# A change to a kernel

A Trainium2 kernel in Tile. Each change is traced through the code before it is run; then its result is given, and at the end why.

## The inputs

From the reference program:

~~~python
D_MODEL = 1024
BATCH = 1
SEQ = 1024
DEPTH = 1
CHUNK = 64
N_MIXERS = 3
N_LAYERS_A = len(range(0, DEPTH, N_MIXERS))
N_LAYERS_B = len(range(1, DEPTH, N_MIXERS))
N_LAYERS_C = len(range(2, DEPTH, N_MIXERS))
RMS_EPS = 1e-6
D_FF = 4 * D_MODEL
CONV_W = 4
GDN_DK = 128
GDN_DV = 128
GDN_HEADS = D_MODEL // GDN_DK
GDN_QK = GDN_HEADS * GDN_DK
GDN_V = GDN_HEADS * GDN_DV
GDN_CONV_CH = 2 * GDN_QK + GDN_V
GDN_IN = GDN_CONV_CH + GDN_V + 2 * GDN_HEADS
S5_GROUP = 16
S5_GROUPS = D_MODEL // S5_GROUP
S5_STATE = 64
M2_INNER = 2 * D_MODEL
M2_HEAD_DIM = 64
M2_HEADS = M2_INNER // M2_HEAD_DIM
M2_GROUPS = 8
M2_HPG = M2_HEADS // M2_GROUPS
M2_STATE = 128
M2_BC = M2_GROUPS * M2_STATE
M2_CONV_CH = M2_INNER + 2 * M2_BC
M2_IN = M2_INNER + M2_CONV_CH + M2_HEADS
kernel_name = "hybrid_gdn_s5_ssd_trunk"
~~~

The reference program's inputs, by name, type and shape:

~~~text
x: float32 [1, 1024, 1024]
norm_mix_g: float32 [1, 1024]
norm_mlp_g: float32 [1, 1024]
mlp_w1: float32 [1, 1024, 4096]
mlp_w2: float32 [1, 4096, 1024]
gdn_w_in: float32 [1, 1024, 4112]
gdn_conv_w: float32 [1, 4, 3072]
gdn_a_log: float32 [1, 8]
gdn_dt_bias: float32 [1, 8]
gdn_o_norm_g: float32 [1, 128]
gdn_w_out: float32 [1, 1024, 1024]
s5_w_in: float32 [0, 1024, 1024]
s5_lam_re: float32 [0, 64, 64]
s5_lam_im: float32 [0, 64, 64]
s5_log_dt: float32 [0, 64]
s5_b_re: float32 [0, 64, 64, 16]
s5_b_im: float32 [0, 64, 64, 16]
s5_c_re: float32 [0, 64, 16, 64]
s5_c_im: float32 [0, 64, 16, 64]
s5_d: float32 [0, 1024]
s5_w_out: float32 [0, 1024, 2048]
m2_w_in: float32 [0, 1024, 6176]
m2_conv_w: float32 [0, 4, 4096]
m2_conv_b: float32 [0, 4096]
m2_dt_bias: float32 [0, 32]
m2_a_log: float32 [0, 32]
m2_d: float32 [0, 32]
m2_norm_g: float32 [0, 2048]
m2_w_out: float32 [0, 2048, 1024]
final_norm_g: float32 [1024]
~~~

## The kernel

This version passes the check below. Lines that stand in the diff are not repeated here, as marked.

~~~python
from contextlib import ExitStack
import concourse.bass as bass
import concourse.tile as tile
from concourse import mybir
from concourse.masks import make_identity
from concourse._compat import with_exitstack
F32 = mybir.dt.float32
F32R = mybir.dt.float32r
AF = mybir.ActivationFunctionType
ALU = mybir.AluOpType
P = 128
T = 1024
D = 1024
KT = D // P
NT = T // P
H = 8
# ... lines 17 to 22 stand in the diff
    tc: tile.TileContext,
    x, g_mix, g_mlp, w1, w2, w_in, conv_w, a_log, dt_bias, g_o, w_out, g_fin,
    out,
):
    nc = tc.nc
    MUL, ADD, SUB = ALU.mult, ALU.add, ALU.subtract
    x = x[0]
    out = out[0]
    w_in = w_in[0]
    w_out = w_out[0]
# ... lines 33 to 39 stand in the diff
    def ps_gemm(name):
        return ps.tile([P, T], F32, tag="gemm", name=name, bufs=2)
    def ps_tp(name):
        return ps.tile([P, 512], F32, tag="tp", name=name, bufs=2)
    ident = const.tile([P, P], F32, tag="ident", name="ident")
# ... lines 45 to 51 stand in the diff
    gm = const.tile([P, H, NT], F32, tag="gm", name="gm")
    grow_d = dram.tile([H, T], F32, tag="grow_d", name="grow_d")
    def rsqrt_pool(dst, src, n):
        nc.gpsimd.tensor_tensor(out=dst, in0=src, in1=mhalf[:, :n], op=ALU.pow)
    def split(h_ap, l_ap, src, eng):
        if eng == "act":
            nc.scalar.copy(h_ap, src)
        elif eng == "pool":
            nc.gpsimd.tensor_scalar(out=h_ap, in0=src, scalar1=1.0, scalar2=1.0, op0=MUL, op1=MUL)
# ... lines 61 to 82 stand in the diff
        rsqrt_pool(ss[:, 1:2], ss[:, 0:1], 1)
        nc.vector.scalar_tensor_tensor(out=hs, in0=src, scalar=ss[:, 1:2], in1=g_bc, op0=MUL, op1=MUL)
        for q in range(2):
            tp = ps_tp(f"tpn_{name}_{q}")
            for j in range(4):
                kt = 4 * q + j
                nc.tensor.transpose(tp[:, j * P : j * P + P], hs[:, kt * P : kt * P + P], ident)
            dh = dstT[:, 0, 4 * q : 4 * q + 4, t * P : t * P + P]
            dl = dstT[:, 1, 4 * q : 4 * q + 4, t * P : t * P + P]
            tv = tp.rearrange("p (j m) -> p j m", m=P)
            nc.scalar.copy(dh, tv)
            nc.vector.tensor_tensor(out=dl, in0=tv, in1=dh.bitcast(F32), op=SUB)
# ... lines 95 to 112 stand in the diff
        nc.sync.dma_start(nea, a_log.partition_broadcast(P))
        nc.scalar.activation(nea, nea, AF.Exp)
        rab = sp.tile([P, KT, 16], F32, tag="rab", name="rab")
        nc.sync.dma_start(rab, w_in[:, 4096:4112].rearrange("(kt p) m -> p kt m", p=P))
        wab = sp.tile([P, KT, 32], F32R, tag="wab", name="wab")
        split(wab[:, :, 0:16], wab[:, :, 16:32], rab, "dve")
        pab = ps_gemm("pab")
        for half in range(2):
            o = pab[0:32, half * 512 : half * 512 + 512]
            for kt in range(KT):
                for hl in range(2):
                    nc.tensor.matmul(o, wab[:, kt, :], xT[:, hl, kt, half * 512 : half * 512 + 512],
                                     start=(kt == 0 and hl == 0), stop=(kt == KT - 1 and hl == 1))
        abT = sp.tile([32, T], F32, tag="abT", name="abT")
        nc.scalar.copy(abT, pab[0:32, :])
        tab = ps_tp("tab")
        for t in range(NT):
            nc.tensor.transpose(tab[:, t * 32 : t * 32 + 32], abT[:, t * P : t * P + P], ident[0:32, 0:32])
        ab2 = sp.tile([P, NT, 32], F32, tag="ab2", name="ab2")
        nc.scalar.copy(ab2.rearrange("p t c -> p (t c)"), tab[:, 0 : NT * 32])
        tt = sp.tile([P, NT, 16], F32, tag="tt", name="tt")
        nc.vector.tensor_tensor(out=tt, in0=ab2[:, :, 0:16], in1=ab2[:, :, 16:32], op=ADD)
        nc.vector.tensor_tensor(out=tt[:, :, 0:8], in0=tt[:, :, 0:8],
                                in1=dtb.unsqueeze(1).broadcast_to([P, NT, H]), op=ADD)
        nc.vector.tensor_scalar(out=tt[:, :, 8:16], in0=tt[:, :, 8:16], scalar1=-1.0, scalar2=0.0, op0=MUL, op1=ADD)
        ea = sp.tile([P, NT, 16], F32, tag="ea", name="ea")
        ua = sp.tile([P, NT, 16], F32, tag="ua", name="ua")
        la = sp.tile([P, NT, 16], F32, tag="la", name="la")
        ra = sp.tile([P, NT, 16], F32, tag="ra", name="ra")
        nc.vector.tensor_scalar(out=ea, in0=tt, scalar1=-1.0, scalar2=0.0, op0=MUL, op1=ADD)
        nc.vector.tensor_tensor(out=ea, in0=ea, in1=tt, op=ALU.max)
        nc.scalar.activation(ea, ea, AF.Exp, scale=-1.0)
        nc.vector.tensor_scalar(out=ua, in0=ea, scalar1=1.0, scalar2=0.0, op0=ADD, op1=ADD)
        nc.scalar.activation(la, ua, AF.Ln)
        nc.vector.scalar_tensor_tensor(out=ea, in0=ua, scalar=-1.0, in1=ea, op0=ADD, op1=SUB)
        nc.vector.reciprocal(ra, ua)
        nc.vector.tensor_tensor(out=ea, in0=ea, in1=ra, op=MUL)
        nc.vector.tensor_tensor(out=la, in0=la, in1=ea, op=SUB)
        nc.vector.scalar_tensor_tensor(out=la, in0=tt, scalar=0.0, in1=la, op0=ALU.max, op1=ADD)
        gg = sp.tile([P, H, NT], F32, tag="gg", name="gg")
        nc.vector.scalar_tensor_tensor(out=gg.rearrange("p h t -> p t h"), in0=la[:, :, 0:8], scalar=-1.0,
                                       in1=nea.unsqueeze(1).broadcast_to([P, NT, H]), op0=MUL, op1=MUL)
        up = sp.tile([P, P], F32, tag="up", name="up")
        nc.gpsimd.memset(up, 1.0)
        nc.gpsimd.affine_select(out=up, in_=up, pattern=[[1, P]], compare_op=ALU.is_ge, fill=0.0,
                                base=0, channel_multiplier=-1)
        nc.vector.tensor_scalar(out=up[0:64, :], in0=up[0:64, :], scalar1=-1.0, scalar2=0.0, op0=ADD, op1=ADD)
        lo = sp.tile([P, P], F32, tag="lo", name="lo")
        hi = sp.tile([P, P], F32, tag="hi", name="hi")
        nc.vector.memset(lo, 0.0)
        nc.vector.memset(hi, 0.0)
        nc.vector.memset(lo[0:64, :], 1.0)
        nc.vector.memset(hi[64:128, :], 1.0)
        pg = ps_tp("pg")
        gv = gg.rearrange("p h t -> p (h t)")
        for i, m in enumerate((up, lo, hi)):
            nc.tensor.matmul(pg[:, i * 64 : i * 64 + 64], m, gv, start=True, stop=True)
        gs = sp.tile([P, 3, 64], F32, tag="gs", name="gs")
        nc.vector.tensor_copy(gs.rearrange("p a b -> p (a b)"), pg[:, 0:192])
        nc.vector.tensor_copy(gm.rearrange("p h t -> p (h t)"), gs[:, 1])
        nc.vector.scalar_tensor_tensor(out=nb, in0=gs[:, 0].rearrange("p (h t) -> p h t", t=NT), scalar=-1.0,
                                       in1=la[:, :, 8:16].rearrange("p t h -> p h t"), op0=MUL, op1=SUB)
        nc.vector.tensor_tensor(out=kd.rearrange("p h t -> p (h t)"), in0=gs[:, 2],
                                in1=nb.rearrange("p h t -> p (h t)"), op=ADD)
        nc.scalar.activation(kd, kd, AF.Exp)
        nc.vector.tensor_tensor(out=cd.rearrange("p h t -> p (h t)"), in0=gs[:, 1], in1=gs[:, 2], op=ADD)
        nc.scalar.activation(cd, cd, AF.Exp)
        tg = ps_tp("tg")
        nc.tensor.transpose(tg[0:64, 0:P], gs[:, 0], ident)
        gT = sp.tile([64, P], F32, tag="gT", name="gT")
        nc.vector.tensor_copy(gT, tg[0:64, 0:P])
        nc.sync.dma_start(grow_d.rearrange("h (t i) -> (h t) i", i=P), gT)
    gdn = tc.tile_pool(name="gdn", bufs=1)
    gp = gdn.__enter__()
    def conv_silu(pt, ct, name):
        r = gp.tile([P, T], F32, tag="conv", name=f"conv_{name}", bufs=3)
        w = lambda i: pvec[:, i * 24 + ct : i * 24 + ct + 1]
        nc.scalar.activation(r, pt, AF.Copy, scale=w(3))
        for s in (1, 2, 3):
            nc.vector.scalar_tensor_tensor(out=r[:, s:], in0=pt[:, : T - s], scalar=w(3 - s), in1=r[:, s:],
                                           op0=MUL, op1=ADD)
        nc.scalar.activation(r, r, AF.Silu)
        return r
    def decay_rows(h, name):
        gbc = gp.tile([P, NT, P], F32, tag="gbc", name=f"gbc_{name}", bufs=1)
        nc.sync.dma_start(gbc.rearrange("p c i -> p (c i)"), grow_d[h].partition_broadcast(P))
        dm = gp.tile([P, NT, P], F32, tag="dm", name=f"dm_{name}", bufs=2)
        nc.gpsimd.affine_select(out=dm, in_=gbc, pattern=[[0, NT], [1, P]], compare_op=ALU.is_ge, fill=-1e30,
                                base=0, channel_multiplier=-1)
        for c in range(NT):
# ... lines 203 to 214 stand in the diff
            tp = ps_tp(f"tpk{h}_{q}")
            for j in range(4):
                c = 4 * q + j
                nc.tensor.transpose(tp[:, j * P : j * P + P], kc[:, c * P : c * P + P], ident)
            nc.scalar.copy(kn[:, 4 * q : 4 * q + 4, :].rearrange("p c d -> p (c d)"), tp)
        for c in range(NT):
            nc.scalar.activation(sq, kn[:, c, :], AF.Square, accum_out=ssk[:, 0, c : c + 1])
# ... lines 222 to 234 stand in the diff
                c = 4 * q + j
                nc.tensor.matmul(tp[:, j * P : j * P + P], kT[:, c, :], kT[:, c, :], start=True, stop=True)
            s = slice(4 * q, 4 * q + 4)
            nc.vector.tensor_tensor(out=X[:, s, :].rearrange("p c d -> p (c d)"), in0=tp,
                                    in1=dm[:, s, :].rearrange("p c d -> p (c d)"), op=MUL)
        nc.gpsimd.tensor_tensor(out=kn, in0=kn, in1=kd[:, h, :].unsqueeze(2).broadcast_to([P, NT, P]), op=MUL)
        return kT, kn, X
    def invert(p, Xs):
        ud = dram.tile([2, 4, NT, 32, 32], F32, tag="ud", name=f"ud{p}", bufs=2)
# ... lines 244 to 250 stand in the diff
                nc.sync.dma_start(ud[e, b].rearrange("c r i -> r c i"), Xs[e][r, :, r])
# ... lines 252 to 263 stand in the diff
            for b in range(4):
                r = slice(32 * b, 32 * b + 32)
                nc.sync.dma_start(X[r, :, r], wd[e, b].rearrange("c r i -> r c i"))
            Y = gp.tile([P, NT, 64], F32, tag="Y", name=f"Y{p}_{e}", bufs=1)
            nc.gpsimd.memset(Y[0:32, :, 32:64], 0.0)
            nc.vector.transpose(Y[0:32, :, 0:32], X[0:32, :, 0:32])
            nc.vector.transpose(Y[32:64, :, 32:64], X[32:64, :, 32:64])
            nc.vector.transpose(Y[64:96, :, 0:32], X[64:96, :, 64:96])
            p1 = ps_tp(f"p1_{p}_{e}").rearrange("p (c a) -> p c a", a=64)
            for c in range(NT):
                for q in range(2):
                    a, b = 64 * q, 64 * q + 32
                    nc.tensor.matmul(p1[b : b + 32, c, 0:32], X[a : a + 32, c, b : b + 32], Y[a : a + 32, c, 0:32],
                                     start=True, stop=True)
            s1 = gp.tile([P, NT, 32], F32, tag="s1", name=f"s1_{p}_{e}", bufs=1)
            for q in range(2):
                b = 64 * q + 32
                nc.scalar.copy(s1[b : b + 32], p1[b : b + 32, :, 0:32])
            p2 = ps_tp(f"p2_{p}_{e}").rearrange("p (c a) -> p c a", a=64)
            for c in range(NT):
                for q in range(2):
                    a, b = 64 * q, 64 * q + 32
                    nc.tensor.matmul(p2[a : a + 32, c, 0:32], s1[b : b + 32, c, :], X[b : b + 32, c, b : b + 32],
                                     start=True, stop=True)
            for q in range(2):
                a, b = 64 * q, 64 * q + 32
                nc.scalar.activation(X[a : a + 32, :, b : b + 32], p2[a : a + 32, :, 0:32], AF.Copy, scale=-1.0)
            nc.vector.transpose(Y[32:64, :, 0:32], X[0:32, :, 32:64])
            p3 = ps_tp(f"p3_{p}_{e}").rearrange("p (c a) -> p c a", a=64)
            for c in range(NT):
                nc.tensor.matmul(p3[64:128, c, :], X[0:64, c, 64:128], Y[0:64, c, :], start=True, stop=True)
            s3 = gp.tile([P, NT, 64], F32, tag="s3", name=f"s3_{p}_{e}", bufs=1)
            nc.scalar.copy(s3[64:128], p3[64:128])
            p4 = ps_tp(f"p4_{p}_{e}").rearrange("p (c a) -> p c a", a=64)
            for c in range(NT):
# ... lines 299 to 307 stand in the diff
        sq = gp.tile([P, P], F32, tag="sq", name=f"sqq{h}", bufs=1)
        for q in range(2):
            tp = ps_tp(f"tpq{h}_{q}")
            for j in range(4):
                c = 4 * q + j
                nc.tensor.transpose(tp[:, j * P : j * P + P], qc[:, c * P : c * P + P], ident)
            for j in range(4):
                c = 4 * q + j
                nc.scalar.activation(sq, tp[:, j * P : j * P + P], AF.Square, accum_out=ssq[:, c : c + 1])
        nc.vector.tensor_scalar(out=ssq, in0=ssq, scalar1=EPS, scalar2=EPS * P, op0=ADD, op1=MUL)
        for q in range(2):
            tp = ps_tp(f"tpqk{h}_{q}")
            for j in range(4):
                c = 4 * q + j
                nc.tensor.matmul(tp[:, j * P : j * P + P], kT[:, c, :], qc[:, c * P : c * P + P], start=True, stop=True)
            s = slice(4 * q, 4 * q + 4)
            nc.vector.tensor_tensor(out=A[:, s, :].rearrange("p c d -> p (c d)"), in0=tp,
                                    in1=A[:, s, :].rearrange("p c d -> p (c d)"), op=MUL)
        for c in range(NT):
            nc.scalar.activation(gbc[:, c, :], gbc[:, c, :], AF.Exp, bias=gm[:, h, c : c + 1])
        nc.vector.tensor_tensor(out=kT, in0=kT, in1=gbc, op=MUL)
        qv = qc.rearrange("p (c i) -> p c i", i=P)
# ... lines 330 to 338 stand in the diff
            tp = ps_tp(f"tpv{h}_{q}")
            for j in range(4):
                c = 4 * q + j
                nc.tensor.transpose(tp[:, j * P : j * P + P], vc[:, c * P : c * P + P], ident)
# ... lines 343 to 360 stand in the diff
                nc.tensor.matmul(ch[:, 0, :], kgT[:, c, :], S, start=True, stop=True)
                R = gp.tile([P, P], F32, tag="R", name=f"R{h}_{c}", bufs=2)
                nc.vector.tensor_tensor(out=R, in0=V[:, c, :], in1=ch[:, 0, :], op=SUB)
            nc.tensor.matmul(ch[:, 1, :], X[:, c, :], R, start=True, stop=True)
            y = gp.tile([P, P], F32, tag="y", name=f"y{h}_{c}", bufs=2)
            nc.scalar.copy(y, ch[:, 1, :])
            if c < NT - 1:
                nc.tensor.matmul(ch[:, 2, :], kdec[:, c, :], y, start=True, stop=True)
                Sn = gp.tile([P, P], F32, tag="S", name=f"S{h}_{c}", bufs=3)
                if c == 0:
                    nc.vector.tensor_copy(Sn, ch[:, 2, :])
                else:
                    nc.vector.scalar_tensor_tensor(out=Sn, in0=S, scalar=cd[:, h, c : c + 1], in1=ch[:, 2, :],
                                                   op0=MUL, op1=ADD)
            if c > 0:
                nc.tensor.matmul(po, qd[:, c, :], S, start=True, stop=False)
            nc.tensor.matmul(po, A[:, c, :], y, start=(c == 0), stop=True)
            if c < NT - 1:
                S = Sn
            j, q = c % 4, c // 4
            if j == 0:
                on = gp.tile([P, 4, P], F32, tag="on", name=f"on{h}_{q}", bufs=1)
                sso = gp.tile([P, 2, 4], F32, tag="sso", name=f"sso{h}_{q}", bufs=2)
            nc.scalar.copy(on[:, j, :], po)
            sq = gp.tile([P, P], F32, tag="sq", name=f"sqo{h}_{c}", bufs=1)
            nc.scalar.activation(sq, on[:, j, :], AF.Square, accum_out=sso[:, 0, j : j + 1])
            if j == 3:
                nc.vector.scalar_tensor_tensor(out=sso[:, 0], in0=sso[:, 0], scalar=1.0 / P,
                                               in1=ssq[:, 4 * q : 4 * q + 4], op0=MUL, op1=ADD)
                rsqrt_pool(sso[:, 1], sso[:, 0], 4)
                nc.vector.tensor_tensor(out=on, in0=on, in1=sso[:, 1].unsqueeze(2).broadcast_to([P, 4, P]), op=MUL)
                tp = ps_tp(f"tpo{h}_{q}")
                for i in range(4):
                    nc.tensor.transpose(tp[:, i * P : i * P + P], on[:, i, :], ident)
                nc.vector.scalar_tensor_tensor(
# ... lines 396 to 473 stand in the diff
                    acc = oT[:, t, :]
                    y = mp.tile([P, D], F32, tag="y", name=f"y{t}", bufs=2)
                    ss = mp.tile([P, 2], F32, tag="ssf", name=f"ssf{t}", bufs=2)
                    nc.scalar.activation(y, acc, AF.Square, accum_out=ss[:, 0:1])
                    nc.vector.tensor_scalar(out=ss[:, 0:1], in0=ss[:, 0:1], scalar1=1.0 / D, scalar2=EPS,
                                            op0=MUL, op1=ADD)
                    rsqrt_pool(ss[:, 1:2], ss[:, 0:1], 1)
                    nc.vector.scalar_tensor_tensor(out=y, in0=acc, scalar=ss[:, 1:2], in1=gx, op0=MUL, op1=MUL)
                    nc.sync.dma_start(out[t * P : t * P + P, :], y)
_INS = [
    ("x", None), ("norm_mix_g", 0), ("norm_mlp_g", 0), ("mlp_w1", None), ("mlp_w2", None), ("gdn_w_in", None),
    ("gdn_conv_w", 0), ("gdn_a_log", 0), ("gdn_dt_bias", 0), ("gdn_o_norm_g", 0), ("gdn_w_out", None),
    ("final_norm_g", None),
]
def kernel(**inputs):
    import numpy as _np
    import concourse.bacc as _bacc
    import concourse.tile as _tile
    from concourse import mybir as _mybir
    from concourse.bass_utils import run_bass_kernel_spmd as _run
    nc = _bacc.Bacc("TRN2", target_bir_lowering=False, num_devices=1, dynamic_dma_scratch_size=1024)
    arrays, args = {}, []
    for name, layer in _INS:
        a = _np.ascontiguousarray(inputs[name])
        arrays[f"in_{name}_dram"] = a
        ap = nc.dram_tensor(f"in_{name}_dram", a.shape, _mybir.dt.from_np(a.dtype), kind="ExternalInput").ap()
        args.append(ap if layer is None else ap[layer])
    o = nc.dram_tensor("out_0_dram", (1, T, D), _mybir.dt.float32, kind="ExternalOutput").ap()
    with _tile.TileContext(nc) as tc:
        trunk_kernel(tc, *args, o)
    r = _run(nc, [arrays], core_ids=[0])
    return r.results[0]["out_0_dram"]
~~~

## The check

Each version is built for the chip and then run in the instruction-level simulator with its race detector on. The run must end, and the outputs must be finite and agree with the reference within bounds. A version can fail by a data race, a semaphore race, a deadlock, NaN or inf, wrong values, a read of memory that it has not written, or a refusal by the build. The simulator fills memory that was never written with NaN and refuses most reads of bytes that still belong to an earlier tile. Tile gives a tile its slot at its first write; tiles of one tag take their slots in the order in which the code first writes them, while other ready work may be reordered; a deadlock over slots is found when the kernel is built.

## Change 1, to the kernel above

~~~diff
--- before.py
+++ after.py
@@ -17,6 +17,8 @@
 FF = 4096
 NF = FF // P
 EPS = 1e-6
+INV_ENG = lambda nc: nc.gpsimd
+NKK = 12
 @with_exitstack
 def trunk_kernel(
     ctx: ExitStack,
@@ -33,7 +35,7 @@
     w1 = w1[0]
     w2 = w2[0]
     const = ctx.enter_context(tc.tile_pool(name="const", bufs=1))
-    wpool = ctx.enter_context(tc.tile_pool(name="wpool", bufs=2))
+    wpool = ctx.enter_context(tc.tile_pool(name="wpool", bufs=1))
     big = ctx.enter_context(tc.tile_pool(name="big", bufs=1))
     ps = ctx.enter_context(tc.tile_pool(name="ps", bufs=1, space=bass.MemoryType.PSUM))
     dram = ctx.enter_context(tc.tile_pool(name="dram", bufs=1, space=bass.MemoryType.DRAM))
@@ -45,7 +47,7 @@
     make_identity(nc, ident)
     mhalf = const.tile([P, 8], F32, tag="mhalf", name="mhalf")
     nc.gpsimd.memset(mhalf, -0.5)
-    pvec = const.tile([P, 97], F32, tag="pvec", name="pvec")
+    pvec = const.tile([P, 105], F32, tag="pvec", name="pvec")
     nb = const.tile([P, H, NT], F32, tag="nb", name="nb")
     kd = const.tile([P, H, NT], F32, tag="kd", name="kd")
     cd = const.tile([P, H, NT], F32, tag="cd", name="cd")
@@ -61,22 +63,25 @@
         else:
             nc.vector.tensor_copy(h_ap, src)
         nc.vector.tensor_tensor(out=l_ap, in0=src, in1=h_ap.bitcast(F32), op=SUB)
+    def load_split(src, shape, name, eng, pool=None, tag="w", bufs=5):
+        pool = pool or wpool
+        lo = pool.tile(shape, F32R, tag=tag, name=f"wl_{name}", bufs=bufs)
+        nc.sync.dma_start(lo.bitcast(F32), src)
+        hi = pool.tile(shape, F32R, tag=tag, name=f"wh_{name}", bufs=bufs)
+        split(hi, lo, lo.bitcast(F32), eng)
+        return hi, lo
     def load_wtile(w, c0, name, eng):
-        raw = wpool.tile([P, KT, P], F32, tag="raw", name=f"raw_{name}")
-        nc.sync.dma_start(raw, w[:, c0 : c0 + P].rearrange("(kt p) m -> p kt m", p=P))
-        hl = wpool.tile([P, 2, KT, P], F32R, tag="whl", name=f"whl_{name}")
-        split(hl[:, 0], hl[:, 1], raw, eng)
-        return hl
-    def gemm_T(pt, hl, act):
+        return load_split(w[:, c0 : c0 + P].rearrange("(kt p) m -> p kt m", p=P), [P, KT, P], name, eng)
+    def gemm_T(pt, w, act):
+        hi, lo = w
         for half in range(2):
             o = pt[:, half * 512 : half * 512 + 512]
+            s = slice(half * 512, half * 512 + 512)
             for kt in range(KT):
-                s = slice(half * 512, half * 512 + 512)
-                nc.tensor.matmul(o, hl[:, 0, kt, :], act[:, 0, kt, s], start=(kt == 0), stop=False)
-                nc.tensor.matmul(o, hl[:, 0, kt, :], act[:, 1, kt, s], start=False, stop=False)
-                nc.tensor.matmul(o, hl[:, 1, kt, :], act[:, 0, kt, s], start=False, stop=(kt == KT - 1))
-    def norm_to_T(src, t, g_bc, dstT, pool, name):
-        hs = pool.tile([P, D], F32, tag="hs", name=f"hs_{name}", bufs=3)
+                nc.tensor.matmul(o, hi[:, kt, :], act[:, 0, kt, s], start=(kt == 0), stop=False)
+                nc.tensor.matmul(o, hi[:, kt, :], act[:, 1, kt, s], start=False, stop=False)
+                nc.tensor.matmul(o, lo[:, kt, :], act[:, 0, kt, s], start=False, stop=(kt == KT - 1))
+    def norm_to_T(src, t, g_bc, dstT, pool, hs, name):
         ss = pool.tile([P, 2], F32, tag="ss", name=f"ss_{name}", bufs=3)
         nc.scalar.activation(hs, src, AF.Square, accum_out=ss[:, 0:1])
         nc.vector.tensor_scalar(out=ss[:, 0:1], in0=ss[:, 0:1], scalar1=1.0 / D, scalar2=EPS, op0=MUL, op1=ADD)
@@ -95,18 +100,43 @@
     xT = big.tile([P, 2, KT, T], F32R, tag="aT", name="xT")
     oT = big.tile([P, NT, D], F32, tag="oT", name="oT")
     with tc.tile_pool(name="setup", bufs=1) as sp:
-        gx = sp.tile([P, D], F32, tag="gx", name="gx")
-        nc.sync.dma_start(gx, g_mix.partition_broadcast(P))
+        xts = []
         for t in range(NT):
-            xt = sp.tile([P, D], F32, tag="xt", name=f"xt_{t}", bufs=4)
+            xt = sp.tile([P, D], F32, tag="xt", name=f"xt_{t}", bufs=NT)
             nc.sync.dma_start(xt, x[t * P : t * P + P, :])
-            norm_to_T(xt, t, gx, xT, sp, f"x{t}")
-        pv = sp.tile([97, P], F32, tag="pv", name="pv")
-        nc.sync.dma_start(pv[0:96, :], conv_w.rearrange("w (c p) -> (w c) p", p=P))
-        nc.sync.dma_start(pv[96:97, :], g_o.rearrange("(o p) -> o p", o=1))
-        tpv = ps_tp("tpv")
-        nc.tensor.transpose(tpv[:, 0:97], pv, ident[0:97, 0:97])
-        nc.vector.tensor_copy(pvec, tpv[:, 0:97])
+            xts.append(xt)
+            if t == 3:
+                pv = sp.tile([105, P], F32, tag="pv", name="pv")
+                nc.sync.dma_start(pv[0:96, :], conv_w.rearrange("w (c p) -> (w c) p", p=P))
+                nc.sync.dma_start(pv[96:97, :], g_o.rearrange("(o p) -> o p", o=1))
+                nc.sync.dma_start(pv[97:105, :], g_mix.rearrange("(o p) -> o p", p=P))
+                tpv = ps_tp("tpv")
+                nc.tensor.transpose(tpv[:, 0:105], pv, ident[0:105, 0:105])
+                nc.vector.tensor_copy(pvec, tpv[:, 0:105])
+        sx = sp.tile([P, 2, NT], F32, tag="sx", name="sx")
+        for g in range(2):
+            for t in range(4 * g, 4 * g + 4):
+                junk = sp.tile([P, D], F32, tag="junk", name=f"junk_{t}", bufs=4)
+                if t % 2 == 0:
+                    nc.scalar.activation(junk, xts[t], AF.Square, accum_out=sx[:, 0, t : t + 1])
+                else:
+                    nc.vector.scalar_tensor_tensor(out=junk, in0=xts[t], scalar=1.0, in1=xts[t], op0=MUL, op1=MUL,
+                                                   accum_out=sx[:, 0, t : t + 1])
+                nc.vector.tensor_scalar(out=sx[:, 0, t : t + 1], in0=sx[:, 0, t : t + 1], scalar1=1.0 / D, scalar2=EPS,
+                                        op0=MUL, op1=ADD)
+                rsqrt_pool(sx[:, 1, t : t + 1], sx[:, 0, t : t + 1], 1)
+                eng = nc.gpsimd if t % 2 == 0 else nc.vector
+                eng.tensor_scalar(out=xts[t], in0=xts[t], scalar1=sx[:, 1, t : t + 1], scalar2=1.0, op0=MUL, op1=MUL)
+            for kt in range(KT):
+                tag = ("tp", "ch")[kt % 2]
+                tp = ps.tile([P, 512], F32, tag=tag, name=f"tpx_{g}_{kt}", bufs=2)
+                for j in range(4):
+                    nc.tensor.transpose(tp[:, j * P : j * P + P], xts[4 * g + j][:, kt * P : kt * P + P], ident)
+                dh = xT[:, 0, kt, g * 512 : g * 512 + 512]
+                dl = xT[:, 1, kt, g * 512 : g * 512 + 512]
+                gk = pvec[:, 97 + kt : 98 + kt]
+                nc.scalar.activation(dh, tp, AF.Copy, scale=gk)
+                nc.vector.scalar_tensor_tensor(out=dl, in0=tp, scalar=gk, in1=dh.bitcast(F32), op0=MUL, op1=SUB)
         dtb = sp.tile([P, H], F32, tag="dtb", name="dtb")
         nea = sp.tile([P, H], F32, tag="nea", name="nea")
         nc.sync.dma_start(dtb, dt_bias.partition_broadcast(P))
@@ -203,12 +233,12 @@
             nc.scalar.activation(dm[:, c, :], dm[:, c, :], AF.Exp, bias=nb[:, h, c : c + 1])
         return gbc, dm
     def k_phase(h):
-        hl = load_wtile(w_in, 1024 + h * P, f"k{h}", "pool")
+        wt = load_wtile(w_in, 1024 + h * P, f"k{h}", "pool")
         pt = ps_gemm(f"pk{h}")
-        gemm_T(pt, hl, xT)
+        gemm_T(pt, wt, xT)
         kc = conv_silu(pt, 8 + h, f"k{h}")
         _, dm = decay_rows(h, f"k{h}")
-        kn = gp.tile([P, NT, P], F32, tag="kk", name=f"kn{h}", bufs=9)
+        kn = gp.tile([P, NT, P], F32, tag="kk", name=f"kn{h}", bufs=NKK)
         ssk = gp.tile([P, 2, NT], F32, tag="ssk", name=f"ssk{h}", bufs=2)
         sq = gp.tile([P, P], F32, tag="sq", name=f"sqk{h}", bufs=1)
         for q in range(2):
@@ -222,13 +252,13 @@
         nc.vector.tensor_scalar(out=ssk[:, 0], in0=ssk[:, 0], scalar1=EPS, scalar2=0.0, op0=ADD, op1=ADD)
         rsqrt_pool(ssk[:, 1], ssk[:, 0], NT)
         nc.vector.tensor_tensor(out=kn, in0=kn, in1=ssk[:, 1].unsqueeze(2).broadcast_to([P, NT, P]), op=MUL)
-        kT = gp.tile([P, NT, P], F32, tag="kk", name=f"kT{h}", bufs=9)
+        kT = gp.tile([P, NT, P], F32, tag="kk", name=f"kT{h}", bufs=NKK)
         for q in range(2):
             tp = ps_tp(f"tpkT{h}_{q}")
             for j in range(4):
                 nc.tensor.transpose(tp[:, j * P : j * P + P], kn[:, 4 * q + j, :], ident)
             nc.scalar.copy(kT[:, 4 * q : 4 * q + 4, :].rearrange("p c d -> p (c d)"), tp)
-        X = gp.tile([P, NT, P], F32, tag="kk", name=f"X{h}", bufs=9)
+        X = gp.tile([P, NT, P], F32, tag="kk", name=f"X{h}", bufs=NKK)
         for q in range(2):
             tp = ps_tp(f"tpkk{h}_{q}")
             for j in range(4):
@@ -244,7 +274,7 @@
         wd = dram.tile([2, 4, NT, 32, 32], F32, tag="wd", name=f"wd{p}", bufs=2)
         us = gp.tile([64, 32, 32], F32, tag="us", name=f"us{p}", bufs=1)
         ws = gp.tile([64, 32, 32], F32, tag="ws", name=f"ws{p}", bufs=1)
-        tm = gp.tile([64, 256], F32, tag="tm", name=f"tm{p}", bufs=1)
+        tm = gp.tile([P, NT * 32], F32, tag="s1", name=f"tm{p}", bufs=1)[0:64]
         for e in range(2):
             for b in range(4):
                 r = slice(32 * b, 32 * b + 32)
@@ -252,12 +282,13 @@
         nc.sync.dma_start(us, ud.rearrange("e b c r i -> (e b c) r i"))
         nc.gpsimd.memset(ws, 0.0)
         nc.gpsimd.memset(ws.rearrange("p r i -> p (r i)")[:, bass.ds(0, 32, 33)], 1.0)
+        tv = tm.rearrange("p c a -> p (c a)") if len(tm.shape) == 3 else tm
         for m in range(31, 0, -1):
             n = 32 - m
-            t3 = tm[:, : m * n].rearrange("p (r i) -> p r i", i=n)
-            nc.vector.tensor_tensor(out=t3, in0=us[:, 0:m, m : m + 1].broadcast_to([64, m, n]),
-                                    in1=ws[:, m : m + 1, m:].broadcast_to([64, m, n]), op=MUL)
-            nc.vector.tensor_tensor(out=ws[:, 0:m, m:], in0=ws[:, 0:m, m:], in1=t3, op=SUB)
+            t3 = tv[:, : m * n].rearrange("p (r i) -> p r i", i=n)
+            INV_ENG(nc).tensor_tensor(out=t3, in0=us[:, 0:m, m : m + 1].broadcast_to([64, m, n]),
+                                      in1=ws[:, m : m + 1, m:].broadcast_to([64, m, n]), op=MUL)
+            INV_ENG(nc).tensor_tensor(out=ws[:, 0:m, m:], in0=ws[:, 0:m, m:], in1=t3, op=SUB)
         nc.sync.dma_start(wd.rearrange("e b c r i -> (e b c) r i"), ws)
         for e in range(2):
             X = Xs[e]
@@ -299,9 +330,9 @@
                 nc.tensor.matmul(p4[0:64, c, :], s3[64:128, c, :], X[64:128, c, 64:128], start=True, stop=True)
             nc.scalar.activation(X[0:64, :, 64:128], p4[0:64], AF.Copy, scale=-1.0)
     def q_phase(h, kT):
-        hl = load_wtile(w_in, h * P, f"q{h}", "pool")
+        wt = load_wtile(w_in, h * P, f"q{h}", "pool")
         pt = ps_gemm(f"pq{h}")
-        gemm_T(pt, hl, xT)
+        gemm_T(pt, wt, xT)
         qc = conv_silu(pt, h, f"q{h}")
         gbc, A = decay_rows(h, f"q{h}")
         ssq = gp.tile([P, NT], F32, tag="ssq", name=f"ssq{h}", bufs=2)
@@ -330,9 +361,9 @@
         nc.vector.tensor_tensor(out=qv, in0=qv, in1=gbc, op=MUL)
         return qv, A, ssq
     def v_phase(h):
-        hl = load_wtile(w_in, 2048 + h * P, f"v{h}", "pool")
+        wt = load_wtile(w_in, 2048 + h * P, f"v{h}", "pool")
         pt = ps_gemm(f"pv{h}")
-        gemm_T(pt, hl, xT)
+        gemm_T(pt, wt, xT)
         vc = conv_silu(pt, 16 + h, f"v{h}")
         V = gp.tile([P, NT, P], F32, tag="V", name=f"V{h}", bufs=2)
         for q in range(2):
@@ -343,18 +374,18 @@
             nc.scalar.copy(V[:, 4 * q : 4 * q + 4, :].rearrange("p c d -> p (c d)"), tp)
         return V
     def g_phase(h):
-        hl = load_wtile(w_in, 3072 + h * P, f"g{h}", "pool")
+        wt = load_wtile(w_in, 3072 + h * P, f"g{h}", "pool")
         pt = ps_gemm(f"pg{h}")
-        gemm_T(pt, hl, xT)
-        sg = gp.tile([P, T], F32, tag="sg", name=f"sg{h}", bufs=1)
+        gemm_T(pt, wt, xT)
+        sg = gp.tile([P, T], F32, tag="sg" if h < H - 1 else "kk", name=f"sg{h}", bufs=1 if h < H - 1 else NKK)
         nc.scalar.activation(sg, pt, AF.Silu)
         return sg
     def scan(h, kgT, kdec, X, qd, A, V, ssq, sg):
         S = None
         on = None
         for c in range(NT):
-            ch = ps.tile([P, 3, P], F32, tag="ch", name=f"ch{h}_{c}", bufs=1)
-            po = ps.tile([P, P], F32, tag="po", name=f"po{h}_{c}", bufs=1)
+            ch = ps.tile([P, 4, P], F32, tag="ch", name=f"ch{h}_{c}", bufs=2)
+            po = ch[:, 3, :]
             if c == 0:
                 R = V[:, 0, :]
             else:
@@ -396,78 +427,87 @@
                     out=oT[:, 4 * q : 4 * q + 4, h * P : h * P + P], in0=tp.rearrange("p (t m) -> p t m", m=P),
                     scalar=pvec[:, 96:97], in1=sg[:, q * 512 : q * 512 + 512].rearrange("p (t m) -> p t m", m=P),
                     op0=MUL, op1=MUL)
-    for p in range(H // 2):
-        ks = [k_phase(2 * p + e) for e in range(2)]
-        invert(p, [k[2] for k in ks])
-        for e in range(2):
-            h = 2 * p + e
-            kT, kn, X = ks[e]
-            qd, A, ssq = q_phase(h, kT)
-            V = v_phase(h)
-            sg = g_phase(h)
-            scan(h, kT, kn, X, qd, A, V, ssq, sg)
+            yield
+    ks = {0: k_phase(0), 1: k_phase(1)}
+    invert(0, [ks[0][2], ks[1][2]])
+    for h in range(H - 2):
+        ks[h + 2] = k_phase(h + 2)
+        if h % 2 == 1:
+            invert((h + 1) // 2, [ks[h + 1][2], ks[h + 2][2]])
+        kT, kn, X = ks.pop(h)
+        qd, A, ssq = q_phase(h, kT)
+        V = v_phase(h)
+        sg = g_phase(h)
+        for _ in scan(h, kT, kn, X, qd, A, V, ssq, sg):
+            pass
+    scans = []
+    qv = {}
+    for h in (H - 2, H - 1):
+        qd, A, ssq = q_phase(h, ks[h][0])
+        qv[h] = (qd, A, v_phase(h), ssq)
+    for h in (H - 2, H - 1):
+        scans.append(scan(h, *ks[h], *qv[h], g_phase(h)))
+    for _ in zip(*scans):
+        pass
+    hT = big.tile([P, 2, KT, T], F32R, tag="aT", name="hT")
+    gx = gp.tile([P, D], F32, tag="gbc", name="gx2", bufs=1)
+    nc.sync.dma_start(gx, g_mlp.partition_broadcast(P))
+    wo = []
+    for k in range(KT):
+        wo.append(load_split(w_out[k * P : k * P + P, :], [P, D], f"o{k}", "act", gp,
+                             *(("kk", NKK) if k < 6 else ("conv", 3) if k == 6 else ("V", 2))))
+    for t in range(NT):
+        ov = oT[:, t, :].rearrange("p (k m) -> p k m", m=P)
+        oh = [wpool.tile([P, KT, P], F32R, tag="w", name=f"oh{t}_{i}", bufs=5) for i in range(2)]
+        split(oh[0], oh[1], ov, "act")
+        acc = oT[:, t, :]
+        nc.sync.dma_start(acc, x[t * P : t * P + P, :])
+        pt = ps_gemm(f"pm{t}")
+        for n in range(2):
+            o = pt[:, n * 512 : n * 512 + 512]
+            s = slice(n * 512, n * 512 + 512)
+            for k in range(KT):
+                nc.tensor.matmul(o, oh[0][:, k, :], wo[k][0][:, s], start=(k == 0), stop=False)
+                nc.tensor.matmul(o, oh[0][:, k, :], wo[k][1][:, s], start=False, stop=False)
+                nc.tensor.matmul(o, oh[1][:, k, :], wo[k][0][:, s], start=False, stop=(k == KT - 1))
+        nc.vector.tensor_tensor(out=acc, in0=acc, in1=pt, op=ADD)
+        hs = gp.tile([P, D], F32, tag="dm", name=f"hs{t}", bufs=2)
+        norm_to_T(acc, t, gx, hT, gp, hs, f"h{t}")
     gdn.__exit__(None, None, None)
-    hT = big.tile([P, 2, KT, T], F32R, tag="aT", name="hT")
-    with tc.tile_pool(name="proj", bufs=1) as pp:
-        gx = pp.tile([P, D], F32, tag="gx2", name="gx2")
-        nc.sync.dma_start(gx, g_mlp.partition_broadcast(P))
-        wo = []
-        for k in range(KT):
-            raw = wpool.tile([P, D], F32, tag="raw", name=f"raw_o{k}")
-            nc.sync.dma_start(raw, w_out[k * P : k * P + P, :])
-            hl = pp.tile([P, 2, D], F32R, tag="wo", name=f"wo{k}", bufs=KT)
-            split(hl[:, 0], hl[:, 1], raw, "act")
-            wo.append(hl)
-        for t in range(NT):
-            oh = pp.tile([P, 2, KT, P], F32R, tag="oh", name=f"oh{t}", bufs=2)
-            ov = oT[:, t, :].rearrange("p (k m) -> p k m", m=P)
-            split(oh[:, 0], oh[:, 1], ov, "act")
-            acc = oT[:, t, :]
-            nc.sync.dma_start(acc, x[t * P : t * P + P, :])
-            pt = ps_gemm(f"pm{t}")
-            for n in range(2):
-                o = pt[:, n * 512 : n * 512 + 512]
-                s = slice(n * 512, n * 512 + 512)
-                for k in range(KT):
-                    nc.tensor.matmul(o, oh[:, 0, k, :], wo[k][:, 0, s], start=(k == 0), stop=False)
-                    nc.tensor.matmul(o, oh[:, 0, k, :], wo[k][:, 1, s], start=False, stop=False)
-                    nc.tensor.matmul(o, oh[:, 1, k, :], wo[k][:, 0, s], start=False, stop=(k == KT - 1))
-            nc.vector.tensor_tensor(out=acc, in0=acc, in1=pt, op=ADD)
-            norm_to_T(acc, t, gx, hT, pp, f"h{t}")
     B = 2
     with tc.tile_pool(name="mlp", bufs=1) as mp:
         gx = mp.tile([P, D], F32, tag="gx3", name="gx3")
         nc.sync.dma_start(gx, g_fin.partition_broadcast(P))
+        def hidden(f):
+            w = load_wtile(w1, f * P, f"w1_{f}", "act")
+            wt2 = load_split(w2[f * P : f * P + P, :], [P, D], f"w2_{f}", "pool", mp, "w2", 7)
+            pt = ps_gemm(f"pf{f}")
+            gemm_T(pt, w, hT)
+            hd = mp.tile([P, 2, T], F32R, tag="hid", name=f"hid{f}", bufs=4)
+            for half in range(2):
+                s = slice(half * 512, half * 512 + 512)
+                r = mp.tile([P, 512], F32, tag="r", name=f"r{f}_{half}", bufs=4)
+                nc.scalar.activation(r, pt[:, s], AF.Relu)
+                nc.vector.tensor_tensor(out=r, in0=r, in1=r, op=MUL)
+                split(hd[:, 0, s], hd[:, 1, s], r, "act")
+            return hd, wt2
+        ahead = [hidden(0)]
         for fb in range(NF // B):
-            hid, w2t = [], []
-            for b in range(B):
-                f = fb * B + b
-                hl = load_wtile(w1, f * P, f"w1_{f}", "act")
-                raw = mp.tile([P, D], F32, tag="raw2", name=f"raw2_{f}", bufs=2)
-                nc.sync.dma_start(raw, w2[f * P : f * P + P, :])
-                wl = mp.tile([P, 2, D], F32R, tag="w2hl", name=f"w2hl_{f}", bufs=3)
-                split(wl[:, 0], wl[:, 1], raw, "pool")
-                w2t.append(wl)
-                pt = ps_gemm(f"pf{f}")
-                gemm_T(pt, hl, hT)
-                hd = mp.tile([P, 2, T], F32R, tag="hid", name=f"hid{f}", bufs=4)
-                for half in range(2):
-                    s = slice(half * 512, half * 512 + 512)
-                    r = mp.tile([P, 512], F32, tag="r", name=f"r{f}_{half}", bufs=4)
-                    nc.scalar.activation(r, pt[:, s], AF.Relu)
-                    nc.vector.tensor_tensor(out=r, in0=r, in1=r, op=MUL)
-                    split(hd[:, 0, s], hd[:, 1, s], r, "act")
-                hid.append(hd)
+            while len(ahead) < B + 1 and fb * B + len(ahead) < NF:
+                ahead.append(hidden(fb * B + len(ahead)))
+            hid = [a[0] for a in ahead[:B]]
+            w2t = [a[1] for a in ahead[:B]]
+            del ahead[:B]
             for t in range(NT):
                 for n in range(2):
                     s = slice(n * 512, n * 512 + 512)
-                    tag = ("tp", "ch", "tp", "po")[(2 * t + n) % 4]
-                    p2 = ps.tile([P, 512], F32, tag=tag, name=f"p2_{fb}_{t}_{n}", bufs=2 if tag == "tp" else 1)
+                    tag = ("tp", "ch")[n]
+                    p2 = ps.tile([P, 512], F32, tag=tag, name=f"p2_{fb}_{t}_{n}", bufs=2)
                     for b in range(B):
                         m = slice(t * P, t * P + P)
-                        nc.tensor.matmul(p2, hid[b][:, 0, m], w2t[b][:, 0, s], start=(b == 0), stop=False)
-                        nc.tensor.matmul(p2, hid[b][:, 0, m], w2t[b][:, 1, s], start=False, stop=False)
-                        nc.tensor.matmul(p2, hid[b][:, 1, m], w2t[b][:, 0, s], start=False, stop=(b == B - 1))
+                        nc.tensor.matmul(p2, hid[b][:, 0, m], w2t[b][0][:, s], start=(b == 0), stop=False)
+                        nc.tensor.matmul(p2, hid[b][:, 0, m], w2t[b][1][:, s], start=False, stop=False)
+                        nc.tensor.matmul(p2, hid[b][:, 1, m], w2t[b][0][:, s], start=False, stop=(b == B - 1))
                     acc = oT[:, t, s]
                     nc.vector.tensor_tensor(out=acc, in0=acc, in1=p2, op=ADD)
                 if fb == NF // B - 1:
~~~

### Trace

1. Diff, in order.
   - `INV_ENG` (gpsimd) and `NKK = 12`.
   - `wpool` bufs goes to 1; `pvec` goes from 97 to 105 columns.
   - `load_split`: tag `w`, 5 slots, split in place. `gemm_T` takes a pair. `norm_to_T` takes `hs`.
   - Setup: 8 `xt`, 4 `junk`, `sx`. Transposes go to PSUM tags `tp`/`ch`; `g_mix` moves into `pvec[:, 97:105]`.
   - `kk` goes to 12 slots; `tm` moves into tag `s1`; the inversion moves to gpsimd.
   - `sg` of head 7 goes into `kk`. `ch` becomes `[P, 4, P]` with 2 slots, and `po` becomes `ch[:, 3, :]`.
   - `scan` becomes a generator. Heads 0 to 5 are drained one at a time; heads 6 and 7 advance together by `zip(*scans)`.
   - The output projection moves inside `gdn`, using tags `kk`, `conv`, `V`, `gbc`, `dm`.
   - MLP: `w2` 7 slots, one `hidden` ahead, PSUM tags `tp`/`ch`.

2. SBUF while `gdn` is open, in bytes per partition.
   - const: 512 + 32 + 420 + 4·256 = 1988. big: 65536 + 32768 = 98304. wpool: 5·4096 = 20480. Subtotal 120772.
   - gdn: conv 12288, gbc 4096, dm 8192, kk 49152, ssk 128, sq 512, us 4096, ws 4096, s1 1024, Y 2048, s3 2048, ssq 64, V 8192, sg 4096, R 1024, y 1024, S 1536, on 2048, sso 64, ss 24. Subtotal 105752.
   - Total 226524. The active partition is 229376; less the 1024 of `dynamic_dma_scratch_size=1024` it is 228352. Rounding small tiles to 32 bytes adds about 100. It fits by about 1.7 KB, if nothing else is reserved.

3. PSUM: `gemm` 2 × 4 KiB is 4 banks, `tp` is 2, and `ch` at 4·128·4 = 2048 bytes × 2 is 2. That makes 8 banks, and `po` has no tag left. The MLP and setup also use `ch` with bufs=2. The count is exactly full.

4. Setup operands. `pv` rows 0:96, 96:97 and 97:105 are all written before `tpv`. `pvec[:, 97 + kt]` holds `g_mix[kt*128 + p]`, which matches the feature partition after the transpose. `xts[t]` is scaled by the rsqrt before the transposes. The `dl` instruction computes tp·gk − dh, the low part. Values hold.

5. Does the shared bank break the `po` accumulation? `po` opens with `nc.tensor.matmul(po, qd[:, c, :], S, start=True, stop=False)`. A start flag of another region in the bank between it and the `A` matmul would clear its written bits; the Trainium skill's PSUM page says the clear covers the whole bank in the written quadrants. In code order `ch[:, 1]` and `ch[:, 2]` come before it. Their readers, `nc.scalar.copy(y, ch[:, 1, :])` and the `Sn` instruction, are on other engines and touch the same tile's bank. Bank-level dependencies therefore hold the `po` start behind them. Nothing writes that tile between the two `po` matmuls. At c = 0 only the start matmul runs; at c = 7 there is no `ch[:, 2]`. Sound.

6. `kk` occupancy. Three tiles per head (`kn`, `kT`, `X`). At h = 0 heads 0, 1, 2 make 9; at h = 1 heads 1, 2, 3 make 9 after head 0 leaves. At the end heads 6 and 7 hold 6, and `sg7` makes 7. `wo` for k < 6 takes 12 more in order as slots free up. No tile of heads 6 and 7 needs a `wo` tile, so 12 slots suffice.

7. The inversion on gpsimd. `us`, `ws` and `tm` are SBUF, partitions 0:64, so legal memory for the engine. The largest m·n is 16·16 = 256, which fits `tm`. Every core keeps to its own partitions, and the tracked dependencies order the pairs.

8. Argument order: `scan(h, *ks[h], *qv[h], g_phase(h))` yields kT, kn, X, then qd, A, V, ssq, then sg. This matches the signature.

9. Before the interleaved scans: `conv` is taken by qc6, vc6, qc7, vc7; qc6 and qc7 stay and vc6 is released, so 3 slots serve. `dm` holds A6 and A7, `V` holds V6 and V7, `ssq` two. Each fits.

10. Which tiles inside `scan` live across a `yield`? `S` (3 slots), `on` and `sso` (2 slots). `on` is kept from c = 0 to c = 3: `on = gp.tile([P, 4, P], F32, tag="on", name=f"on{h}_{q}", bufs=1)`, an unchanged line with one slot. `sq` also has `bufs=1`.
    By hand under `zip(*scans)`:
    - Trip c = 0, head 6: `nc.scalar.copy(on[:, 0, :], po)` gives `on6_0` the only slot; `sqo6_0` takes the `sq` slot and frees it.
    - Trip c = 0, head 7: the copy into `on7_0` is its first write, and it needs the release of `on6_0`.
    - `on6_0` is last read by the four `tpo6_0` transposes at c = 3, so it is also waiting for the copies and squares of head 6 at c = 1, 2, 3.

11. Can the scheduler move head 6 ahead of the blocked copy and so free the slot? First writes of one tag keep code order. For `sq` that order is `sqo6_0`, `sqo7_0`, `sqo6_1`. `sqo7_0` is written by `nc.scalar.activation(sq, on[:, j, :], AF.Square, ...)`, which reads `on7_0`, and that has no slot. `sqo6_1` cannot be written before `sqo7_0`. The square at c = 1 of head 6 reads `on6_0` and is one of the accessors its release waits for.
    The cycle is: `on7_0` waits for the release of `on6_0`; that waits for `sqo6_1`; that waits for `sqo7_0`; that waits for `on7_0`. No schedule opens it.

12. A second cycle through PSUM. `ch7_0` stays held, since its quarter `po` is read by the blocked copy. `ch6_1` takes the other slot, then `ch7_1` takes it and is held for the same reason. `ch6_2` then has no bank, so head 6 never reaches c = 3.
    In the sequential loop for heads 0 to 5, `on{h}_0` is finished at c = 3 before `on{h}_1` is written at c = 4, so one slot is enough there.

13. Remaining places. In the projection, `oh` reads `oT[:, t]` before the DMA of `x` overwrites it, and the access is tracked. `hT` takes tag `aT` after the last GEMM on `xT`. In the MLP, three `hidden` results hold 6 of 7 `w2` slots and 3 of 4 `hid`; the fourth block's `lo` takes the seventh slot and its `hi` waits for the released pair, which comes from earlier code. No fault there.

14. Weighing: space is tight but adds up, and the shared PSUM bank is closed by the bank dependencies. The interleaving of heads 6 and 7 over the one-slot tags `on` and `sq` forms a wait cycle on every schedule, which should show while the kernel is being built. The forecast is a deadlock over slots.

Verdict before the run: it deadlocks (chance of passing: 4 in 100).

### Result

The version deadlocked.

~~~text
DeadlockException: Deadlock detected!
Tile wl_o7_5348 (needed by I-5349, InstDMACopy from kernel.py::69) is waiting for a slot of tag 'V' of pool 'gdn' (bufs=2); all of that tag's slots are held by V6_4725, V7_4915.
Tile wh_o6_5345 (needed by I-5346, InstTensorCopy from kernel.py::60) is waiting for a slot of tag 'conv' of pool 'gdn' (bufs=3); all of that tag's slots are held by conv_q6_4602, conv_q7_4792, wl_o6_5343.
Tile on7_0_5061 (needed by I-5063, InstTensorCopy from kernel.py::415) is waiting for a slot of tag 'on' of pool 'gdn' (bufs=1); all of that tag's slots are held by on6_0_5048.
Tile ch6_2_5096 (needed by I-5097, InstMatmult from kernel.py::392) is waiting for a slot of tag 'ch' of pool 'ps' (bufs=2); all of that tag's slots are held by ch7_0_5053, ch7_1_5081.
Tile wh_o2_5325 (needed by I-5326, InstTensorCopy from kernel.py::60) is waiting for a slot of tag 'kk' of pool 'gdn' (bufs=12); all of that tag's slots are held by X6_3426, X7_3934, kT6_3413, kT7_3921, kn6_3387, kn7_3895, sg7_5038, wh_o0_5315, wh_o1_5320, wl_o0_5313, wl_o1_5318, wl_o2_5323.
If the tiles on a line above must be live at the same time, raise bufs= for their tag or give some of them another tag.
  line 542, in kernel: with _tile.TileContext(nc) as tc:
~~~

## Trying a fix

Steps 10 and 11 found it: `on7_0` waits for the single `on` slot held by `on6_0`. The `ch6_2` line is step 12's follow-on. The repair gives `on7` spare `kk` slots; a second `on` slot needs 2048 bytes, more than step 2's margin.

~~~diff
--- before.py
+++ after.py
@@ -411,5 +411,6 @@
             j, q = c % 4, c // 4
             if j == 0:
-                on = gp.tile([P, 4, P], F32, tag="on", name=f"on{h}_{q}", bufs=1)
+                on = gp.tile([P, 4, P], F32, tag="on" if h < H - 1 else "kk", name=f"on{h}_{q}",
+                             bufs=1 if h < H - 1 else NKK)
                 sso = gp.tile([P, 2, 4], F32, tag="sso", name=f"sso{h}_{q}", bufs=2)
             nc.scalar.copy(on[:, j, :], po)
~~~

Head 7 no longer competes for `on`, so `sqo7_0` can run and release `sq`. Seven held `kk` slots become eight, at most nine, of 12; the `wo` tiles follow in code order. `S`, `R`, `y`, `sso` and `ch` fit the interleaving in code order. No byte is added. The remaining risk is a fault in the setup, projection or MLP that the deadlock hid, or the narrow SBUF margin. Chance of passing: 82 in 100.

The patched version was refused by the build.

~~~text
DOES NOT COMPILE: [INTERNAL_ERROR] [NCC_INLA001] Unhandled exception with message: === BIR verification failed ===
Reason: Instruction output is consumed by FP32r matmult I-378 but is not rounded to FP32r
Instruction: I-371
Opcode: DMACopy
Instruction Source: (DMACopy: I-371)Source Kernel "kernel:"File "kernel.py",line 69
Output index: 0
Argument AP:
Access Pattern: [[1024,128],[128,8],[1,128]]
Offset: 0
Memory Location: {wl_k0_370}@SB<0,3168>(128x4096)#Internal DebugInfo: <wl_k0_370||[128, 8, 128]>
[cut]
~~~

### A second try, on top of the first

The wait cycle is gone: the build now gets past slot allocation to verification, where a fault that the deadlock hid shows; the message is cut after its trace begins. It names I-371, the DMA into `wl_k0_370`, whose output FP32r matmul I-378 consumes without rounding. Change 1 brought this in with `nc.sync.dma_start(lo.bitcast(F32), src)`: `lo` first holds the raw weights, then `split` overwrites it in place with the rounded low part. The refusal shows that the later write does not excuse the DMA into that location. A repair can land the raw weights in a tile that no matmul reads, as the earlier `raw` tile did. Tag `w` of `wpool` has room for it, and mending `load_split` covers every caller.

~~~diff
--- before.py
+++ after.py
@@ -67,7 +67,8 @@
         pool = pool or wpool
         lo = pool.tile(shape, F32R, tag=tag, name=f"wl_{name}", bufs=bufs)
-        nc.sync.dma_start(lo.bitcast(F32), src)
+        raw = wpool.tile(shape, F32, tag="w", name=f"raw_{name}", bufs=5)
+        nc.sync.dma_start(raw, src)
         hi = pool.tile(shape, F32R, tag=tag, name=f"wh_{name}", bufs=bufs)
-        split(hi, lo, lo.bitcast(F32), eng)
+        split(hi, lo, raw, eng)
         return hi, lo
     def load_wtile(w, c0, name, eng):
~~~

Both matmul operands are now written only by the rounding instructions of `split`, as before the change. The raw tile is 4096 bytes, the size of a `w` slot, so no space is added. A weight load holds at most three of five `w` slots and then two; the projection and `w2` loads borrow one each, so code order always proceeds. Remaining risks are another refusal, a race or wrong values further on, since nothing has run yet. Chance of passing: 80 in 100.

The patched version passed the check.

The run confirms the two patches together; the first alone was refused, the second alone was not run, and the patched version was not run on a chip. The first try looked for a hidden fault in the setup, the projection or the MLP, but the refusal names `wl_k0`, a weight load in the key phase of head 0. The patches cure the deadlock and meet the build's rounding rule. By the printed code every matmul reads `lo` only after `split` has rewritten it, so the second patch does not change the values that the matmuls read. The interleaving stays, but landing weights in place is given up: each load takes one more `w` slot for `raw`, leaving less room to load ahead. For `on7`, tag `gbc` would also do in the code's order: it is idle during these scans. That was not run.

## Why change 1 failed

A tile waits until a slot of its tag is released; the message and the stated slot behaviour give that rule. The old loop drained one scan before the next, so one `on` slot was enough there.

The second rule comes from the refusal: a plain DMA of fp32 weights from a kernel input may not write a tile that an FP32r matmul reads, even if a rounding instruction rewrites it first. Before the change, `raw` and `whl` were separate tiles.

On a chip. The build stops while the instructions are being ordered, so no program exists and nothing reaches a chip.

The trace in hindsight. The forecast of a deadlock over slots was right. Step 10 decided it, and step 12 predicted the message's `ch` line exactly.

Step 11's cycle through `sq` follows from the rule on first-write order, but the message names no `sq` tile. The patched version keeps `sq` at one slot, so that tag alone blocks nothing once head 7's `on` tiles have slots of their own.

Step 6's count agrees with the message: six tiles of heads 6 and 7, `sg7` and five `wo` tiles fill 12 slots. Step 2's sum recounts to 226524 bytes. The patched version adds none and builds, so the layout fits; how much more would fit was not tested.

The trace missed the second fault. Step 1 notes that `load_split` splits in place, but no later step asks which instructions write a tile that an FP32r matmul reads. Step 13's "No fault there" is therefore false: the projection and the MLP load their weights through the same `load_split`. Step 5's shared `ch`/`po` bank remains in the patched version, which passed.

To carry over. When sequential generators are interleaved, list every tile that stays live across a `yield` and count, for each tag, the slots that all running generators hold at once. Then check which PSUM tiles a blocked first write keeps held. Where an FP32r matmul reads a tile, list every writer of that tile, a DMA included, and look at each that does not round its output to FP32r: a plain DMA of fp32 data from a kernel input is refused.
